# A change to a kernel

A Trainium2 kernel in Tile. Each change is traced through the code before it is run; then its result is given, and at the end why.

## The inputs

From the reference program:

~~~python
D_MODEL = 1024
BATCH = 1
SEQ = 1024
DEPTH = 2
HEAD_DIM = 64
ROT_DIM = HEAD_DIM // 4
ROPE_THETA = 500000.0
A_HEADS = (D_MODEL // 2) // (2 * HEAD_DIM)
B_HEADS = (D_MODEL // 2) // HEAD_DIM
KV_LORA = D_MODEL // 4
IDX_HEADS = 4
IDX_DIM = 64
TOPK_MAX = 256
QBLOCK = 128
C_WIDTH = D_MODEL // 2
CONV_W = 3
POOL_WINDOWS = (2, 4, 8, 16)
POOL_WIDTH = D_MODEL // 2
POOL_GROUP = POOL_WIDTH // len(POOL_WINDOWS)
MEM_LEN = 256
X_HEADS = 4
X_HEAD_DIM = D_MODEL // 8
D_FF = 4 * D_MODEL
EPS = 1e-6
N_EVEN = (DEPTH + 1) // 2
N_ODD = DEPTH // 2
EVEN_SPLITS = (A_HEADS * 2 * HEAD_DIM, A_HEADS * 2 * HEAD_DIM, A_HEADS * 2 * HEAD_DIM,
               B_HEADS * HEAD_DIM, KV_LORA, IDX_HEADS * IDX_DIM, IDX_DIM, IDX_HEADS)
EVEN_IN = sum(EVEN_SPLITS)
ODD_SPLITS = (C_WIDTH, C_WIDTH, C_WIDTH, POOL_WIDTH)
ODD_IN = sum(ODD_SPLITS)
kernel_name = 'hybrid_diff_dsa_conv_pool_trunk'
~~~

The reference program's inputs, by name, type and shape:

~~~text
x: float32 [1, 1024, 1024]
mem: float32 [1, 256, 1024]
positions: int32 [1, 1024]
g_mix: float32 [2, 1024]
g_xattn: float32 [2, 1024]
g_mem: float32 [2, 1024]
g_mlp: float32 [2, 1024]
wq_x: float32 [2, 1024, 512]
wkv_x: float32 [2, 1024, 1024]
gq_x: float32 [2, 128]
gk_x: float32 [2, 128]
wo_x: float32 [2, 512, 1024]
w_up: float32 [2, 1024, 4096]
w_down: float32 [2, 4096, 1024]
w_in_e: float32 [1, 1024, 2628]
gq_a: float32 [1, 64]
gk_a: float32 [1, 64]
lam_q1: float32 [1, 64]
lam_k1: float32 [1, 64]
lam_q2: float32 [1, 64]
lam_k2: float32 [1, 64]
g_sub_a: float32 [1, 128]
g_kv_b: float32 [1, 256]
w_kv_up_b: float32 [1, 256, 1024]
gq_b: float32 [1, 64]
gk_b: float32 [1, 64]
g_kidx: float32 [1, 64]
w_out_e: float32 [1, 1024, 1024]
w_in_o: float32 [1, 1024, 2048]
conv_w: float32 [1, 3, 512]
w_pool: float32 [1, 4, 128, 128]
pool_scale: float32 [1, 512]
w_out_o: float32 [1, 1024, 1024]
~~~

## The kernel

This version passes the check below. Parts that the changes do not touch are left out, as marked.

~~~python
from contextlib import ExitStack
import numpy as np
import concourse.bass as bass
import concourse.tile as tile
from concourse import mybir
from concourse.masks import make_identity
F32 = mybir.dt.float32
F32R = mybir.dt.float32r
BF = mybir.dt.bfloat16
I32 = mybir.dt.int32
AF = mybir.ActivationFunctionType
ALU = mybir.AluOpType
AX = mybir.AxisListType
PSUM = bass.MemoryType.PSUM
DRAM = bass.MemoryType.DRAM
P = 128
D = 1024
S = 1024
NC = D // P
NT = S // P
HW_ = 512
EPS = 1e-6
TOPK = 256
NEG = -1e30
BIG = 3.0e38
LAM_INIT = 0.8 - 0.6 * float(np.exp(-0.3 * 0))
INV = [float(v) for v in (np.float32(500000.0) ** (-np.arange(0, 16, 2, dtype=np.float32) / np.float32(16.0))).astype(np.float32)]
# ... lines 28 to 34 stand in the diff
         w_pool, pool_scale, w_out_o, out, dbg=None):
    nc = tc.nc
    act = nc.scalar.activation
    V = nc.vector
    G = nc.gpsimd
# ... lines 40 to 46 stand in the diff
        return st.enter_context(tc.tile_pool(name=name, bufs=bufs, **kw))
    cp = pool("const")
    dr = pool("dram", DRAM)
# ... lines 50 to 55 stand in the diff
    G.memset(ones_d, 1.0 / D)
    ones_h = cp.tile([P, P], F32, name="ones_h")
    G.memset(ones_h, 1.0 / P)
    epst = cp.tile([P, 1], F32, name="epst")
    G.memset(epst, EPS)
    grow = cp.tile([P, P], F32, name="grow")
    G.memset(grow, 0.0)
    gat = {}
    row = 0
    for nm, ap in (("g_mix", g_mix), ("g_xattn", g_xattn), ("g_mem", g_mem), ("g_mlp", g_mlp),
                   ("conv_w", conv_w.rearrange("o i c -> (o i) c")), ("pool_scale", pool_scale),
                   ("gq_x", gq_x), ("gk_x", gk_x), ("g_kv_b", g_kv_b), ("g_sub_a", g_sub_a)):
        v = ap.rearrange("l (c p) -> (l c) p", p=P)
        n = v.shape[0]
        nc.scalar.dma_start(grow[row:row + n, :], v)
        gat[nm] = row
        row += n
    gcol = cp.tile([P, P], F32, name="gcol")
# ... lines 74 to 83 stand in the diff
    def zero(o, like):
        V.tensor_scalar(o, like, BIG, 0.0, op0=ALU.is_gt, op1=ALU.mult)
    def mm3(ps, a, b, first, last):
        (aH, aL), (bH, bL) = a, b
        nc.tensor.matmul(ps, aH, bH, start=first, stop=False)
        nc.tensor.matmul(ps, aH, bL, start=False, stop=False)
        nc.tensor.matmul(ps, aL, bH, start=False, stop=last)
    def newton(o, v, y, t, eps):
        V.scalar_tensor_tensor(t, v, eps, y, op0=ALU.add, op1=ALU.mult)
        V.scalar_tensor_tensor(t, t, -0.5, y, op0=ALU.mult, op1=ALU.mult)
        V.scalar_tensor_tensor(o, t, 1.5, y, op0=ALU.add, op1=ALU.mult)
    def rsqrt(o, ms, y, t, scale=1.0):
        if scale != 1.0:
            V.tensor_scalar(ms, ms, scale, None, op0=ALU.mult)
        act(y, ms, AF.Ln, bias=epst)
# ... lines 99 to 116 stand in the diff
    def kcols(w, c0, n):
        return w.rearrange("(c p) n -> p c n", p=P)[:, :, c0:c0 + n]
    att = ExitStack()
    ap_ = pool("att", st=att)
    bias = ap_.tile([P, EOFF[NT]], BF, name="bias")
    fq = ap_.tile([P, NT, 16], F32, name="fq")
    nfq = ap_.tile([P, NT, 16], F32, name="nfq")
    fk = ap_.tile([P, NT, 16], F32, name="fk")
    lam = ap_.tile([P, 1], F32, name="lam")
    tri = ap_.tile([P, 256], BF, name="tri")
    identb = ap_.tile([P, P], BF, name="identb")
    V.tensor_copy(identb, ident)
    G.memset(tri, 0.0)
    G.affine_select(tri[:, :P], tri[:, :P], pattern=[[-1, P]], compare_op=ALU.is_ge, fill=NEG, base=0,
                    channel_multiplier=1)
    G.memset(tri[:, P:], NEG)
    V.tensor_copy(bias[:, 0:256], tri)
    G.memset(bias[:, 256:384], 0.0)
    V.tensor_copy(bias[:, 384:512], tri[:, :P])
    p1 = ExitStack()
    lp = pool("p1", st=p1)
    opp = pool("op1", st=p1)
    psp = pool("ps1", PSUM, st=p1)
    wunit = mk_w(p1, 4)
    def mm(name):
        return psp.tile([P, 512], F32, name=name, tag="mm", bufs=8)
    def op(name):
        return opp.tile([P, HW_], F32R, name=name, tag="op", bufs=32)
    def tmp(name, dt=F32):
        return lp.tile([P, 512], dt, name=name, tag="tmp", bufs=4)
    def sm(name, shape):
        return lp.tile(shape, F32, name=name, tag=name)
    xs = []
    for t in range(NT):
# ... lines 151 to 159 stand in the diff
    ssq = sm("ssq", [P, NT])
    r = sm("r", [P, NT])
    r16 = sm("r16", [P, NT])
# ... lines 163 to 175 stand in the diff
                nc.tensor.transpose(ps[:, i * P:(i + 1) * P], xs[4 * hf + i][:, c * P:(c + 1) * P], ident)
            H, L = op("xgH"), op("xgL")
# ... lines 178 to 213 stand in the diff
        return t_
    gqa = grow_bc(gq_a, 64, "gqa")
    gka = grow_bc(gk_a, 64, "gka")
    gqb = grow_bc(gq_b, 64, "gqb")
    gkb = grow_bc(gk_b, 64, "gkb")
    gki = grow_bc(g_kidx, 64, "gki")
    l1 = grow_bc(lam_q1, 64, "l1", tag="qky", bufs=4)
    l2 = grow_bc(lam_k1, 64, "l2", tag="qky", bufs=4)
    l3 = grow_bc(lam_q2, 64, "l3", tag="qky", bufs=4)
    l4 = grow_bc(lam_k2, 64, "l4", tag="qky", bufs=4)
    le = sm("le", [P, 2])
    V.tensor_mul(l1, l1, l2)
    V.tensor_mul(l3, l3, l4)
    V.tensor_reduce(le[:, 0:1], l1, axis=AX.X, op=ALU.add)
    V.tensor_reduce(le[:, 1:2], l3, axis=AX.X, op=ALU.add)
    act(le, le, AF.Exp)
    V.tensor_sub(lam, le[:, 0:1], le[:, 1:2])
    V.tensor_scalar(lam, lam, LAM_INIT, None, op0=ALU.add)
    def rope(E, v, t0, nt, nh, tag):
        co = cosT[:, t0:t0 + nt, None, :].to_broadcast([P, nt, nh, 8])
        si = sinT[:, t0:t0 + nt, None, :].to_broadcast([P, nt, nh, 8])
        a, b = v[:, :, :, 0:8], v[:, :, :, 8:16]
        sh = [P, nt, nh, 8]
        n = nt * nh * 8
        if n > 64:
            ts_ = [tmp("rp")[:, :n] for i in range(4)]
        else:
            ts_ = [lp.tile([P, n], F32, name=f"rp{i}", tag=f"rp{i}", bufs=2) for i in range(4)]
        ts_ = [z.rearrange("p (a b c) -> p a b c", a=nt, b=nh) for z in ts_]
        E.tensor_mul(ts_[0], a, co)
        E.tensor_mul(ts_[1], b, si)
        E.tensor_mul(ts_[2], b, co)
        E.tensor_mul(ts_[3], a, si)
# ... lines 247 to 474 stand in the diff
                for i in range(2):
                    nc.tensor.transpose(ps[:, (2 * d_ + i) * P:(2 * d_ + i + 1) * P],
                                        mnat[i][:, (c + d_) * P:(c + d_ + 1) * P], ident)
            H, L = op("mH"), op("mL")
            for d_ in range(2):
# ... lines 480 to 503 stand in the diff
                    H, L = mo[c]
                    sl = slice(i * P, (i + 1) * P)
                    mm3(ps, (H[:, sl], L[:, sl]), (w[c // 4][0][:, c % 4, :], w[c // 4][1][:, c % 4, :]),
                        c == 0, c == NC - 1)
# ... lines 508 to 513 stand in the diff
    p2 = ExitStack()
    up = pool("p2", st=p2)
    psp2 = pool("ps2", PSUM, st=p2)
    def pm2(name):
        return psp2.tile([P, 512], F32, name=name, tag="mm", bufs=4)
    mix = []
    for u in range(8):
        isA = u < 4
# ... lines 522 to 534 stand in the diff
        G.tensor_sub(qs[:, :, :, 64:128], qv, qs[:, :, :, 0:64].bitcast(F32))
        V.tensor_copy(qs[:, :, :, 128:192], qs[:, :, :, 0:64].bitcast(F32))
        kv_ = kt.rearrange("p t (h e) -> p t h e", h=2)
        G.tensor_mul(kv_, kv_, fk[:, :, 2 * u:2 * u + 2][:, :, :, None].to_broadcast([P, NT, 2, 64]))
        ks = up.tile([P, NT, 2, 128], F32R, name="ks", tag="stk", bufs=1)
        act(ks[:, :, :, 0:64], kv_, AF.Copy)
        G.tensor_sub(ks[:, :, :, 64:128], kv_, ks[:, :, :, 0:64].bitcast(F32))
        qT = up.tile([P, NT, 4, P], F32R, name="qT", tag="qT", bufs=2)
        kT = up.tile([P, 2, S], F32R, name="kT", tag="kT", bufs=2)
        for g in range(4):
            ps = pm2("ktp")
            for c in range(2):
                for i in range(2):
                    nc.tensor.transpose(ps[:, (2 * c + i) * P:(2 * c + i + 1) * P],
                                        ks[:, 2 * g + i, c, :].bitcast(F32), ident)
            V.tensor_copy(kT[:, :, 256 * g:256 * g + 256], ps.rearrange("p (c n) -> p c n", c=2))
        for t in range(NT):
            ps = pm2("qtp")
            for c in range(2):
                for j in range(2):
                    nc.tensor.transpose(ps[:, (2 * c + j) * P:(2 * c + j + 1) * P],
                                        qs[:, t, c, 64 * j:64 * j + 128].bitcast(F32), ident)
            act(qT[:, t].rearrange("p a b -> p (a b)"), ps, AF.Copy)
        if isA:
            vH = up.tile([P, NT, P], F32R, name="vH", tag="vH", bufs=2)
            vL = up.tile([P, NT, P], F32R, name="vL", tag="vL", bufs=2)
            act(vH, vt, AF.Copy)
            G.tensor_sub(vL, vt, vH.bitcast(F32))
        else:
            vH = up.tile([P, NT, 4, 64], F32R, name="vHb", tag="vH", bufs=2)
            vL = up.tile([P, NT, 4, 64], F32R, name="vLb", tag="vL", bufs=2)
            vv = vt.rearrange("p t (h e) -> p t h e", h=2)
# ... lines 567 to 571 left out
        for j in range(4):
            nh = 1 if isA else 2
            PT = []
            for h in range(nh):
                pair = []
                for nm in ("PH", "PL"):
                    t_ = up.tile([P, NT, 256], F32R, name=nm, tag="PT", bufs=4)
# ... lines 579 to 581 left out
            for t in (2 * j, 2 * j + 1):
                ext = EXT[t]
# ... lines 584 to 588 left out
                for c in range(2):
                    ps = psp2.tile([P, 1024], F32, name="lg", tag="lg", bufs=2)
                    for k0 in range(0, ext, 512):
                        kn = min(512, ext - k0)
# ... lines 593 to 604 left out
                    if isA:
                        V.tensor_reduce(mx[:, c:c + 1], ps[:, :ext], axis=AX.X, op=ALU.max)
                        src = ps
                    else:
                        V.tensor_tensor_reduce(pt[:, :ext], ps[:, :ext], bias[:, EOFF[t]:EOFF[t] + ext],
                                               op0=ALU.add, op1=ALU.max, scale=1.0, scalar=-3e38,
                                               accum_out=mx[:, c:c + 1])
                        src = pt
                    hd = 2 * u + c
                    V.tensor_mul(nb[:, c:c + 1], mx[:, c:c + 1], nfq[:, t, hd:hd + 1])
                    act(pt[:, :ext], src[:, :ext], AF.Exp, bias=nb[:, c:c + 1], scale=fq[:, t, hd:hd + 1],
                        accum_out=su[:, c:c + 1])
# ... lines 617 to 631 left out
                for h, pp in enumerate(heads):
                    for k0 in range(0, t + 1, 4):
                        kn = min(4, t + 1 - k0)
# ... lines 635 to 651 left out
            dst = mx_[:, j * 256:(j + 1) * 256]
            if isA:
                sq = up.tile([P, 256], F32, name="asq", tag="asq", bufs=1)
# ... lines 655 to 659 left out
                t2 = up.tile([P, 256], F32, name="at", tag="at", bufs=1)
# ... lines 661 to 672 left out
    wunit = mk_w(top, 4)
    def mm(name):
        return psp3.tile([P, 512], F32, name=name, tag="mm", bufs=8)
    def op(name):
        return opp3.tile([P, HW_], F32R, name=name, tag="op", bufs=32)
    def tmp(name, dt=F32):
        return lp3.tile([P, 512], dt, name=name, tag="tmp", bufs=5)
    hs = [slice(0, HW_), slice(HW_, S)]
    xT = []
    for c in range(NC):
        t_ = xp.tile([P, S], F32, name=f"xT{c}")
        nc.sync.dma_start(t_, xTd[c])
        xT.append(t_)
    class Stage:
# ... lines 687 to 691 left out
        def chunk(self, hf, c):
            src = xT[c][:, hs[hf]]
# ... lines 694 to 721 left out
        for hf in range(2):
# ... lines 723 to 731 left out
    for hf in range(2):
# ... lines 733 to 740 left out
    def cross(l, s, nxt):
        ph = ExitStack()
# ... lines 743 to 753 left out
        scale = float(P) ** -0.5
        wq = [wunit(kcols(wq_x[l], h * P, P), NC, P, "wq") for h in range(4)]
        o = [[None] * 4 for _ in range(2)]
        for hf in range(2):
# ... lines 758 to 774 left out
            PT = [[(op("PH"), op("PL")) for _ in range(2)] for _ in range(4)] if False else None
            PT = [[None, None] for _ in range(4)]
# ... lines 777 to 860 left out
    G.iota(rec, pattern=[[1, 16]], base=1, channel_multiplier=0, allow_small_or_imprecise_dtypes=True)
# ... lines 862 to 867 left out
        for hf in range(2):
# ... lines 869 to 922 left out
        for hf in range(2):
# ... lines 924 to 949 left out
        ps = mm("fin")
# ... lines 951 to 962 left out
def kernel(**inputs):
# ... lines 964 to 967 left out
    for name in _INS:
        a = np.ascontiguousarray(inputs[name])
        arrays[f"in_{name}_dram"] = a
        args.append(nc.dram_tensor(f"in_{name}_dram", a.shape, mybir.dt.from_np(a.dtype), kind="ExternalInput").ap())
    args.append(nc.dram_tensor("out_0_dram", (1, S, D), F32, kind="ExternalOutput").ap())
# ... lines 973 to 976 left out
~~~

## The check

Each version is built for the chip and then run in the instruction-level simulator with its race detector on. The run must end, and the outputs must be finite and agree with the reference within bounds. A version can fail by a data race, a semaphore race, a deadlock, NaN or inf, wrong values, a read of memory that it has not written, or a refusal by the build. The simulator fills memory that was never written with NaN and refuses most reads of bytes that still belong to an earlier tile. Tile gives a tile its slot at its first write; tiles of one tag take their slots in the order in which the code first writes them, while other ready work may be reordered; a deadlock over slots is found when the kernel is built.

## Change 1, to the kernel above

~~~diff
--- before.py
+++ after.py
@@ -28,7 +28,17 @@
 EXT = [max(256, (t + 1) * P) for t in range(NT)]
 EOFF = [sum(EXT[:t]) for t in range(NT + 1)]
 SOFF = [sum(EXT[2:t]) for t in range(2, NT + 1)]
-HALF_PI = float(np.pi / 2)
+def drain(gen):
+    for _ in gen:
+        pass
+def weave(side, filler, each=None):
+    for want in side:
+        want = want if each is None else each
+        while want > 0:
+            v = next(filler, None)
+            if v is None:
+                break
+            want -= v
 def body(tc, x, mem, positions, g_mix, g_xattn, g_mem, g_mlp, wq_x, wkv_x, gq_x, gk_x,
          wo_x, w_up, w_down, w_in_e, gq_a, gk_a, lam_q1, lam_k1, lam_q2, lam_k2,
          g_sub_a, g_kv_b, w_kv_up_b, gq_b, gk_b, g_kidx, w_out_e, w_in_o, conv_w,
@@ -40,7 +50,7 @@
     dbg = dbg or {}
     def tap(name, ap):
         if name in dbg:
-            nc.sync.dma_start(dbg[name], ap)
+            nc.gpsimd.dma_start(dbg[name], ap)
     top = ExitStack()
     def pool(name, space=None, st=top, bufs=1):
         kw = {} if space is None else dict(space=space)
@@ -50,6 +60,7 @@
     auxp = pool("aux")
     def aux(name, dt=F32):
         return auxp.tile([P, 1040], dt, name=name, tag="aux", bufs=8)
+    nc.scalar.preload_act_table_set("natural_log_exp_and_others")
     ident = cp.tile([P, P], F32, name="ident")
     make_identity(nc, ident)
     ones_d = cp.tile([P, P], F32, name="ones_d")
@@ -74,10 +85,10 @@
     def gc(nm, i):
         j = gat[nm] + i
         return gcol[:, j:j + 1]
-    def split(src, H, L, scale=None):
+    def split(src, H, L, scale=None, E=None):
         if scale is None:
             act(H, src, AF.Copy)
-            V.tensor_sub(L, src, H.bitcast(F32))
+            (E or V).tensor_sub(L, src, H.bitcast(F32))
         else:
             act(H, src, AF.Copy, scale=scale)
             V.scalar_tensor_tensor(L, src, scale, H.bitcast(F32), op0=ALU.mult, op1=ALU.subtract)
@@ -99,18 +110,16 @@
         act(y, y, AF.Exp, scale=-0.5)
         newton(o, ms, y, t, EPS)
     xTd = dr.tile([NC, P, S], F32, name="xTd")
-    qd = dr.tile([S, D], F32, name="qd")
-    kd = dr.tile([S, D], F32, name="kd")
-    vd = dr.tile([S, D], F32, name="vd")
+    qkvd = dr.tile([S, 8, 3, P], F32, name="qkvd")
     mkvd = dr.tile([2, 2, P, 1024], F32, name="mkvd")
     def mk_w(st, n):
         wp = pool("wp", st=st)
-        def wunit(src, a, b, name):
+        def wunit(src, a, b, name, E=None):
             raw = wp.tile([P, 1024], F32, name=name + "r", tag="wr", bufs=2)
             nc.sync.dma_start(raw[:, :a * b].rearrange("p (a b) -> p a b", a=a), src)
             H = wp.tile([P, 1024], F32R, name=name + "h", tag="wh", bufs=n)
             L = wp.tile([P, 1024], F32R, name=name + "l", tag="wl", bufs=n)
-            split(raw[:, :a * b], H[:, :a * b], L[:, :a * b])
+            split(raw[:, :a * b], H[:, :a * b], L[:, :a * b], E=E)
             return (H[:, :a * b].rearrange("p (a b) -> p a b", a=a),
                     L[:, :a * b].rearrange("p (a b) -> p a b", a=a))
         return wunit
@@ -151,9 +160,9 @@
         xt = aux(f"x{t}")
         nc.sync.dma_start(xt[:, :D], x[0, t * P:(t + 1) * P, :])
         xs.append(xt)
-    widx = []
-    for i, (k0, k1) in enumerate(((0, 3), (3, 6), (6, 8))):
-        widx.append(wunit(kcols(w_in_e[0], 2304, 324)[:, k0:k1, :], k1 - k0, 324, f"wi{i}"))
+        if t == 3:
+            widx = [wunit(kcols(w_in_e[0], 2304, 324)[:, k0:k1, :], k1 - k0, 324, "wi", V)
+                    for k0, k1 in ((0, 3), (3, 6), (6, 8))]
     pg = mm("pg")
     nc.tensor.transpose(pg[:, :P], grow, ident)
     V.tensor_copy(gcol, pg[:, :P])
@@ -163,13 +172,7 @@
     ry = sm("ry", [P, NT])
     rt = sm("rt", [P, NT])
     xg = [[None] * NC for _ in range(2)]
-    for hf in range(2):
-        for t in range(4 * hf, 4 * hf + 4):
-            jk = lp.tile([P, 1024], BF, name="junk", tag="junk", bufs=1)
-            act(jk, xs[t][:, :D], AF.Square, accum_out=ssq[:, t:t + 1])
-        sl = slice(4 * hf, 4 * hf + 4)
-        rsqrt(r[:, sl], ssq[:, sl], ry[:, sl], rt[:, sl], 1.0 / D)
-        V.tensor_scalar(r16[:, sl], r[:, sl], 1.0 / 16.0, None, op0=ALU.mult)
+    def prep_x(hf):
         for c in range(NC):
             ps = mm("xtp")
             for i in range(4):
@@ -178,36 +181,59 @@
             split(ps, H, L, gc("g_mix", c))
             xg[hf][c] = (H, L)
             xc = tmp("xc")
-            V.tensor_copy(xc, ps)
-            nc.scalar.dma_start(xTd[c, :, hf * HW_:(hf + 1) * HW_], xc)
+            if c % 2:
+                V.tensor_copy(xc, ps)
+            else:
+                act(xc, ps, AF.Copy)
+            nc.sync.dma_start(xTd[c, :, hf * HW_:(hf + 1) * HW_], xc)
+            yield 0.5
+    def stat_x(hf):
+        for t in range(4 * hf, 4 * hf + 4):
+            jk = lp.tile([P, 1024], BF, name="junk", tag="junk", bufs=1)
+            act(jk, xs[t][:, :D], AF.Square, accum_out=ssq[:, t:t + 1])
+        sl = slice(4 * hf, 4 * hf + 4)
+        rsqrt(r[:, sl], ssq[:, sl], ry[:, sl], rt[:, sl], 1.0 / D)
+        V.tensor_scalar(r16[:, sl], r[:, sl], 1.0 / 16.0, None, op0=ALU.mult)
+    drain(prep_x(0))
+    stat_x(0)
     cosT = lp.tile([P, NT, 8], F32, name="cosT")
     sinT = lp.tile([P, NT, 8], F32, name="sinT")
     posi = lp.tile([P, NT], I32, name="posi")
     nc.scalar.dma_start(posi, positions.rearrange("o (t p) -> p (o t)", p=P))
     posf = sm("posf", [P, NT])
     V.tensor_copy(posf, posi)
-    ang = sm("ang", [P, NT, 8])
+    ang = lp.tile([P, NT, 8], F32, name="ang", tag="qky", bufs=4)
     for i in range(8):
         V.tensor_scalar(ang[:, :, i], posf, INV[i], None, op0=ALU.mult)
-    nn = sm("nn", [P, NT, 8])
-    rr = sm("rr", [P, NT, 8])
+    nn = lp.tile([P, NT, 8], F32, name="nn", tag="qky", bufs=4)
+    rr = lp.tile([P, NT, 8], F32, name="rr", tag="qky", bufs=4)
     c1, c2 = 6.25, 17.0 / 512.0
     rest = 2 * np.pi - c1 - c2
     c3 = float(np.round(rest * 2 ** 22) / 2 ** 22)
     c4 = float(np.float32(rest - c3))
     MAGIC = 12582912.0
-    for tb, off, ph in ((sinT, 0.0, 0.0), (cosT, 0.25, HALF_PI)):
-        V.tensor_scalar(nn, ang, float(1 / (2 * np.pi)), off, op0=ALU.mult, op1=ALU.add)
-        V.tensor_scalar(nn, nn, MAGIC, None, op0=ALU.add)
-        V.tensor_scalar(nn, nn, MAGIC, None, op0=ALU.subtract)
-        V.scalar_tensor_tensor(rr, nn, -c1, ang, op0=ALU.mult, op1=ALU.add)
-        V.scalar_tensor_tensor(rr, nn, -c2, rr, op0=ALU.mult, op1=ALU.add)
-        V.scalar_tensor_tensor(rr, nn, -c3, rr, op0=ALU.mult, op1=ALU.add)
-        V.scalar_tensor_tensor(rr, nn, -c4, rr, op0=ALU.mult, op1=ALU.add)
-        if ph:
-            V.tensor_scalar(rr, rr, ph, None, op0=ALU.add)
-        V.tensor_scalar(rr, rr, 3.1415925, -3.1415925, op0=ALU.min, op1=ALU.max)
-        act(tb, rr, AF.Sin)
+    V.tensor_scalar(nn, ang, float(1 / (2 * np.pi)), None, op0=ALU.mult)
+    V.tensor_scalar(nn, nn, MAGIC, None, op0=ALU.add)
+    V.tensor_scalar(nn, nn, MAGIC, None, op0=ALU.subtract)
+    for cc, src in ((c1, ang), (c2, rr), (c3, rr), (c4, rr)):
+        V.scalar_tensor_tensor(rr, nn, -cc, src, op0=ALU.mult, op1=ALU.add)
+    V.tensor_scalar(rr, rr, 0.5, None, op0=ALU.mult)
+    r2 = lp.tile([P, NT, 8], F32, name="r2", tag="qky", bufs=4)
+    V.tensor_mul(r2, rr, rr)
+    def horner(o, cs):
+        V.tensor_scalar(o, r2, cs[-1], cs[-2], op0=ALU.mult, op1=ALU.add)
+        for cc in cs[-3::-1]:
+            V.tensor_mul(o, o, r2)
+            V.tensor_scalar(o, o, cc, None, op0=ALU.add)
+    fac = [1.0]
+    for i in range(1, 16):
+        fac.append(fac[-1] * i)
+    horner(nn, [(-1.0) ** i / fac[2 * i + 1] for i in range(7)])
+    V.tensor_mul(nn, nn, rr)
+    horner(rr, [(-1.0) ** i / fac[2 * i] for i in range(8)])
+    V.scalar_tensor_tensor(sinT, nn, 2.0, rr, op0=ALU.mult, op1=ALU.mult)
+    V.scalar_tensor_tensor(cosT, nn, -2.0, nn, op0=ALU.mult, op1=ALU.mult)
+    V.tensor_scalar(cosT, cosT, 1.0, None, op0=ALU.add)
     def grow_bc(ap, n, nm, **kw):
         t_ = lp.tile([P, n], F32, name=nm, **kw)
         nc.scalar.dma_start(t_, ap.to_broadcast([P, n]))
@@ -247,228 +273,310 @@
         E.tensor_sub(a, ts_[0], ts_[1])
         E.tensor_add(b, ts_[2], ts_[3])
     idxs = lp.tile([P, NT, 324], F32, name="idxs")
-    for t in range(NT):
-        ps = mm("pidx")
-        hf, i = divmod(t, 4)
-        for c in range(NC):
-            H, L = xg[hf][c]
-            wH, wL = widx[c // 3]
+    def idx_proj(ts_):
+        for t in ts_:
+            ps = mm("pidx")
+            hf, i = divmod(t, 4)
             sl = slice(i * P, (i + 1) * P)
-            mm3(ps[:, :324], (H[:, sl], L[:, sl]), (wH[:, c % 3, :], wL[:, c % 3, :]), c == 0, c == NC - 1)
-        act(idxs[:, t, :320], ps[:, :320], AF.Copy, scale=r[:, t:t + 1])
-        act(idxs[:, t, 320:324], ps[:, 320:324], AF.Copy, scale=r16[:, t:t + 1])
-    kiv = idxs[:, :, 256:320]
-    ksq = tmp("ksq").rearrange("p (a b) -> p a b", a=NT)
-    act(ksq, kiv, AF.Square)
-    kms = sm("kms", [P, NT])
+            for c in range(NC):
+                H, L = xg[hf][c]
+                wH, wL = widx[c // 3]
+                mm3(ps[:, :324], (H[:, sl], L[:, sl]), (wH[:, c % 3, :], wL[:, c % 3, :]), c == 0, c == NC - 1)
+            act(idxs[:, t, :320], ps[:, :320], AF.Copy, scale=r[:, t:t + 1])
+            act(idxs[:, t, 320:324], ps[:, 320:324], AF.Copy, scale=r16[:, t:t + 1])
+            yield 3.3
+    px = prep_x(1)
+    next(px)
+    weave(px, idx_proj(range(4)), 1.65)
+    stat_x(1)
+    ki_ms = sm("kms", [P, NT])
     kf = sm("kf", [P, NT])
-    V.tensor_reduce(kms, ksq, axis=AX.X, op=ALU.add)
-    rsqrt(kf, kms, ry, rt, 1.0 / 64)
-    V.tensor_mul(kiv, kiv, kf[:, :, None].to_broadcast([P, NT, 64]))
-    V.tensor_mul(kiv, kiv, gki[:, None, :].to_broadcast([P, NT, 64]))
-    rope(V, idxs[:, :, :320].rearrange("p t (h e) -> p t h e", e=64), 0, NT, 5, "i")
-    tap("idxs", idxs)
     kis = aux("kis", F32R)[:, :1024].rearrange("p (t e) -> p t e", t=NT)
-    act(kis[:, :, :64], kiv, AF.Copy)
-    V.tensor_sub(kis[:, :, 64:], kiv, kis[:, :, :64].bitcast(F32))
     kiT = aux("kiT", F32R)
-    for g in range(2):
+    def idx_fin(hf):
+        sl = slice(4 * hf, 4 * hf + 4)
+        kiv = idxs[:, sl, 256:320]
+        ksq = tmp("ksq")[:, :256].rearrange("p (a b) -> p a b", a=4)
+        act(ksq, kiv, AF.Square)
+        V.tensor_reduce(ki_ms[:, sl], ksq, axis=AX.X, op=ALU.add)
+        rsqrt(kf[:, sl], ki_ms[:, sl], ry[:, sl], rt[:, sl], 1.0 / 64)
+        V.tensor_mul(kiv, kiv, kf[:, sl, None].to_broadcast([P, 4, 64]))
+        V.tensor_mul(kiv, kiv, gki[:, None, :].to_broadcast([P, 4, 64]))
+        rope(V, idxs[:, sl, :320].rearrange("p t (h e) -> p t h e", e=64), 4 * hf, 4, 5, "i")
+        act(kis[:, sl, :64], kiv, AF.Copy)
+        V.tensor_sub(kis[:, sl, 64:], kiv, kis[:, sl, :64].bitcast(F32))
+    def kit(hf):
         ps = mm("kitp")
         for i in range(4):
-            nc.tensor.transpose(ps[:, i * P:(i + 1) * P], kis[:, 4 * g + i, :].bitcast(F32), ident)
-        V.tensor_copy(kiT[:, g * 512:(g + 1) * 512], ps)
+            nc.tensor.transpose(ps[:, i * P:(i + 1) * P], kis[:, 4 * hf + i, :].bitcast(F32), ident)
+        V.tensor_copy(kiT[:, hf * 512:(hf + 1) * 512], ps)
+    ip = idx_proj(range(4, 8))
+    next(ip)
+    idx_fin(0)
+    next(ip)
+    next(ip)
+    kit(0)
+    next(ip)
+    idx_fin(1)
+    tap("idxs", idxs)
     isc = lp.tile([P, SOFF[-1]], F32, name="isc")
     def iview(t):
         return isc[:, SOFF[t - 2]:SOFF[t - 2] + EXT[t]]
-    for t in range(2, NT):
-        qs = lp.tile([P, 4, 192], F32R, name="qis", tag="qis", bufs=2)
-        qv = idxs[:, t, :256].rearrange("p (h e) -> p h e", h=4)
-        act(qs[:, :, 0:64], qv, AF.Copy)
-        V.tensor_sub(qs[:, :, 64:128], qv, qs[:, :, 0:64].bitcast(F32))
-        act(qs[:, :, 128:192], qv, AF.Copy)
-        qT = aux("qiT", F32R)
-        for j in range(2):
-            ps = mm("qitp")
-            for h in range(4):
-                nc.tensor.transpose(ps[:, h * P:(h + 1) * P], qs[:, h, 64 * j:64 * j + 128].bitcast(F32), ident)
-            V.tensor_copy(qT[:, j * 512:(j + 1) * 512], ps)
-        ext = EXT[t]
-        for k0 in range(0, ext, 512):
-            kn = min(512, ext - k0)
-            m0 = min(k0, ext - 256) if kn < 256 else k0
-            mn = max(kn, 256)
-            dst = iview(t)[:, k0:k0 + kn]
-            for h in range(4):
-                ps = mm("isc")
-                for j in range(2):
-                    nc.tensor.matmul(ps[:, :mn], qT[:, j * 512 + h * P:j * 512 + (h + 1) * P], kiT[:, m0:m0 + mn],
-                                     start=j == 0, stop=j == 1)
-                rl = tmp("rl")
-                act(rl[:, :kn], ps[:, k0 - m0:k0 - m0 + kn], AF.Relu)
-                wi = idxs[:, t, 320 + h:321 + h]
-                if h == 0:
-                    V.tensor_scalar(dst, rl[:, :kn], wi, None, op0=ALU.mult)
-                else:
-                    V.scalar_tensor_tensor(dst, rl[:, :kn], wi, dst, op0=ALU.mult, op1=ALU.add)
-        dg = iview(t)[:, t * P:(t + 1) * P]
-        G.affine_select(dg, dg, pattern=[[-1, P]], compare_op=ALU.is_ge, fill=-BIG, base=0, channel_multiplier=1)
-    tap("isc", isc)
     NS = NT - 2
-    junk = lp.tile([P, 1024], BF, name="junk", tag="junk", bufs=1)
     cnt = sm("cnt", [P, NS])
     krow = sm("krow", [P, NS])
     sgn = sm("sgn", [P, NS])
     kext = sm("kext", [P, NS])
-    for i in range(NS):
-        G.memset(kext[:, i:i + 1], float(EXT[i + 2] - TOPK + 1 - TOPK))
-        V.tensor_scalar(junk[:, :EXT[i + 2]], iview(i + 2), 0.0, None, op0=ALU.is_ge, op1=ALU.add,
-                        accum_out=cnt[:, i:i + 1])
-    V.tensor_scalar(sgn, cnt, float(TOPK), None, op0=ALU.is_lt)
-    V.tensor_mul(krow, sgn, kext)
-    V.tensor_scalar(krow, krow, float(TOPK), None, op0=ALU.add)
-    V.tensor_scalar(sgn, sgn, -2.0, 1.0, op0=ALU.mult, op1=ALU.add)
-    for i in range(NS):
-        V.tensor_scalar(iview(i + 2), iview(i + 2), sgn[:, i:i + 1], None, op0=ALU.mult)
     bits = lp.tile([P, NS], I32, name="bits")
     cand = lp.tile([P, NS], I32, name="cand")
     keep = lp.tile([P, NS], I32, name="keep")
+    need = sm("need", [P, NS])
+    xthr = sm("xthr", [P, NS])
     G.memset(bits, 0)
-    for b in range(30, -1, -1):
-        V.tensor_scalar(cand, bits, 1 << b, None, op0=ALU.bitwise_or)
+    for i in range(NS):
+        G.memset(kext[:, i:i + 1], float(EXT[i + 2] - TOPK + 1 - TOPK))
+    def jnk():
+        return lp.tile([P, 1024], BF, name="junk", tag="junk", bufs=1)
+    DV = [i for i in range(NS) if i % 2]
+    AC = [i for i in range(NS) if i % 2 == 0]
+    COL = {i: k for k, i in enumerate(DV + AC)}
+    ND = len(DV)
+    jact = lp.tile([P, 896], BF, name="jact")
+    kact = sm("kact", [P, NS])
+    def topk():
+        qTs = {}
+        def q_prep(t):
+            qs = lp.tile([P, 4, 192], F32R, name="qis", tag="qis", bufs=2)
+            qv = idxs[:, t, :256].rearrange("p (h e) -> p h e", h=4)
+            act(qs[:, :, 0:64], qv, AF.Copy)
+            V.tensor_sub(qs[:, :, 64:128], qv, qs[:, :, 0:64].bitcast(F32))
+            act(qs[:, :, 128:192], qv, AF.Copy)
+            qTs[t] = (qs, aux("qiT", F32R))
+        def q_tr(t):
+            qs, qT = qTs[t]
+            for j in range(2):
+                ps = mm("qitp")
+                for h in range(4):
+                    nc.tensor.transpose(ps[:, h * P:(h + 1) * P], qs[:, h, 64 * j:64 * j + 128].bitcast(F32), ident)
+                if j:
+                    V.tensor_copy(qT[:, j * 512:(j + 1) * 512], ps)
+                else:
+                    act(qT[:, j * 512:(j + 1) * 512], ps, AF.Copy)
+        q_prep(2)
+        q_prep(3)
+        yield 1.
+        kit(1)
+        q_tr(2)
+        yield 1.
+        for t in range(2, NT):
+            i = t - 2
+            qs, qT = qTs[t]
+            ext = EXT[t]
+            for k0 in range(0, ext, 512):
+                kn = min(512, ext - k0)
+                m0 = min(k0, ext - 256) if kn < 256 else k0
+                mn = max(kn, 256)
+                dst = iview(t)[:, k0:k0 + kn]
+                for h in range(4):
+                    ps = mm("isc")
+                    for j in range(2):
+                        nc.tensor.matmul(ps[:, :mn], qT[:, j * 512 + h * P:j * 512 + (h + 1) * P],
+                                         kiT[:, m0:m0 + mn], start=j == 0, stop=j == 1)
+                    rl = tmp("rl")
+                    act(rl[:, :kn], ps[:, k0 - m0:k0 - m0 + kn], AF.Relu)
+                    wi = idxs[:, t, 320 + h:321 + h]
+                    if h == 0:
+                        V.tensor_scalar(dst, rl[:, :kn], wi, None, op0=ALU.mult)
+                    else:
+                        V.scalar_tensor_tensor(dst, rl[:, :kn], wi, dst, op0=ALU.mult, op1=ALU.add)
+                    if h == 1 and k0 == 0:
+                        if t + 1 < NT:
+                            q_tr(t + 1)
+                        if t + 2 < NT:
+                            q_prep(t + 2)
+                    yield 0.6
+            dg = iview(t)[:, t * P:(t + 1) * P]
+            G.affine_select(dg, dg, pattern=[[-1, P]], compare_op=ALU.is_ge, fill=-BIG / 3, base=0,
+                            channel_multiplier=1)
+        tap("isc", isc)
+        yield 1.
         for i in range(NS):
-            V.tensor_scalar(junk[:, :EXT[i + 2]], iview(i + 2), cand[:, i:i + 1].bitcast(F32), None,
-                            op0=ALU.is_ge, op1=ALU.add, accum_out=cnt[:, i:i + 1])
-        V.tensor_tensor(keep, cnt, krow, op=ALU.is_ge)
-        V.copy_predicated(bits, keep, cand)
-    thr = bits.bitcast(F32)
-    V.tensor_scalar(krow, sgn, -0.5, 0.5, op0=ALU.mult, op1=ALU.add)
-    need = sm("need", [P, NS])
-    onesr = ap_.tile([P, 1], F32, name="onesr")
-    for i in range(NS):
-        t = i + 2
-        ext = EXT[t]
-        v = iview(t)
-        th = thr[:, i:i + 1]
-        V.tensor_scalar(v, v, sgn[:, i:i + 1], None, op0=ALU.mult)
-    xthr = sm("xthr", [P, NS])
-    V.tensor_mul(xthr, thr, sgn)
-    for i in range(NS):
-        t = i + 2
-        ext = EXT[t]
-        v = iview(t)
-        th = xthr[:, i:i + 1]
-        gt = aux("gt")[:, :ext]
-        eq = aux("eq")[:, :ext]
-        cu = aux("cu")[:, :ext]
-        V.tensor_scalar(gt, v, th, None, op0=ALU.is_gt, op1=ALU.add, accum_out=cnt[:, i:i + 1])
-        V.tensor_scalar(need[:, i:i + 1], cnt[:, i:i + 1], -1.0, float(TOPK), op0=ALU.mult, op1=ALU.add)
-        V.tensor_scalar(eq, v, th, None, op0=ALU.is_equal)
-        V.tensor_tensor_scan(cu, eq, eq, 0.0, op0=ALU.add, op1=ALU.bypass)
-        V.scalar_tensor_tensor(eq, cu, need[:, i:i + 1], eq, op0=ALU.is_le, op1=ALU.mult)
-        V.scalar_tensor_tensor(gt, gt, -1.0, eq, op0=ALU.add, op1=ALU.add)
-        V.tensor_scalar(bias[:, EOFF[t]:EOFF[t] + ext], gt, -NEG, None, op0=ALU.mult)
-    tap("bias", bias)
-    def proj(c0, name, evac):
-        w = [wunit(kcols(w_in_e[0], c0, 256)[:, 4 * i:4 * i + 4, :], 4, 256, name + str(i)) for i in range(2)]
+            c = COL[i]
+            V.tensor_scalar(jnk()[:, :EXT[i + 2]], iview(i + 2), 0.0, None, op0=ALU.is_ge, op1=ALU.add,
+                            accum_out=cnt[:, c:c + 1])
+            G.memset(kext[:, c:c + 1], float(EXT[i + 2] - 2 * TOPK + 1))
+            G.memset(kact[:, c:c + 1], float(EXT[i + 2] + 1))
+            yield 1.
+        V.tensor_scalar(sgn, cnt, float(TOPK), None, op0=ALU.is_lt)
+        V.tensor_mul(krow, sgn, kext)
+        V.tensor_scalar(krow, krow, float(TOPK), None, op0=ALU.add)
+        V.tensor_scalar(sgn, sgn, -2.0, 1.0, op0=ALU.mult, op1=ALU.add)
+        V.scalar_tensor_tensor(kact, krow, -2.0, kact, op0=ALU.mult, op1=ALU.add)
+        for i in range(NS):
+            c = COL[i]
+            E = G if i % 2 else V
+            E.tensor_scalar(iview(i + 2), iview(i + 2), sgn[:, c:c + 1], 1.0, op0=ALU.mult, op1=ALU.mult)
+            yield 0.6
+        for b in range(30, -1, -1):
+            V.tensor_scalar(cand, bits, 1 << b, None, op0=ALU.bitwise_or)
+            cf_ = cand.bitcast(F32)
+            for i in AC:
+                c = COL[i]
+                act(jact[:, :EXT[i + 2]], iview(i + 2), AF.Sign, scale=-1.0, bias=cf_[:, c:c + 1],
+                    accum_out=cnt[:, c:c + 1])
+            for i in DV:
+                c = COL[i]
+                V.tensor_scalar(jnk()[:, :EXT[i + 2]], iview(i + 2), cf_[:, c:c + 1], None,
+                                op0=ALU.is_ge, op1=ALU.add, accum_out=cnt[:, c:c + 1])
+            yield 3.2
+            V.tensor_tensor(keep[:, :ND], cnt[:, :ND], krow[:, :ND], op=ALU.is_ge)
+            V.tensor_tensor(keep[:, ND:], cnt[:, ND:], kact[:, ND:], op=ALU.is_le)
+            V.copy_predicated(bits, keep, cand)
+        thr = bits.bitcast(F32)
+        for i in AC:
+            c = COL[i]
+            t = i + 2
+            ext = EXT[t]
+            far = aux("far")[:, :ext]
+            V.tensor_scalar(far, iview(t), thr[:, c:c + 1], BIG, op0=ALU.is_lt, op1=ALU.mult)
+            V.tensor_tensor_reduce(far, far, iview(t), op0=ALU.add, op1=ALU.min, scale=1.0, scalar=BIG,
+                                   accum_out=xthr[:, c:c + 1])
+            yield 1.5
+        V.tensor_copy(xthr[:, :ND], thr[:, :ND])
+        V.tensor_mul(xthr, xthr, sgn)
+        for i in range(NS):
+            t = i + 2
+            c = COL[i]
+            ext = EXT[t]
+            v = iview(t)
+            E = G if i % 2 else V
+            E.tensor_scalar(v, v, sgn[:, c:c + 1], 1.0, op0=ALU.mult, op1=ALU.mult)
+            yield 0.6
+        for i in range(NS):
+            t = i + 2
+            c = COL[i]
+            ext = EXT[t]
+            v = iview(t)
+            th = xthr[:, c:c + 1]
+            gt = aux("gt")[:, :ext]
+            eq = aux("eq")[:, :ext]
+            cu = aux("cu")[:, :ext]
+            V.tensor_scalar(gt, v, th, None, op0=ALU.is_gt, op1=ALU.add, accum_out=cnt[:, c:c + 1])
+            V.tensor_scalar(eq, v, th, None, op0=ALU.is_equal)
+            V.tensor_tensor_scan(cu, eq, eq, 0.0, op0=ALU.add, op1=ALU.bypass)
+            yield 1.5
+            V.tensor_scalar(need[:, c:c + 1], cnt[:, c:c + 1], -1.0, float(TOPK), op0=ALU.mult, op1=ALU.add)
+            V.scalar_tensor_tensor(eq, cu, need[:, c:c + 1], eq, op0=ALU.is_le, op1=ALU.mult)
+            V.scalar_tensor_tensor(gt, gt, -1.0, eq, op0=ALU.add, op1=ALU.add)
+            yield 1.5
+            act(bias[:, EOFF[t]:EOFF[t] + ext], gt, AF.Copy, scale=-NEG)
+            yield 0.5
+        tap("bias", bias)
+    def w_in(c0, name):
+        return lambda: [wunit(kcols(w_in_e[0], c0, 256)[:, 4 * i:4 * i + 4, :], 4, 256, name, G) for i in range(2)]
+    def proj(w, name, evac):
         for t in range(NT):
             hf, i = divmod(t, 4)
             sl = slice(i * P, (i + 1) * P)
-            ps = mm(name + "p")[:, :256]
+            ps = mm(name)[:, :256]
             for c in range(NC):
                 H, L = xg[hf][c]
                 wH, wL = w[c // 4]
                 mm3(ps, (H[:, sl], L[:, sl]), (wH[:, c % 4, :], wL[:, c % 4, :]), c == 0, c == NC - 1)
             evac(ps, t)
+            yield 2.6
     my = sm("my", [P, NT, 4])
     mt = sm("mt", [P, NT, 4])
     mf = sm("mf", [P, NT, 4])
-    def qk_block(mmf, g, dst, tabs, h0, scl, name):
-        ms = lp.tile([P, NT, 4], F32, name="msq", tag="msq", bufs=2)
-        def evac(ps, t):
-            pv = ps.rearrange("p (h e) -> p h e", h=4)
-            sq = lp.tile([P, 4, 64], F32, name="sq", tag="sq", bufs=2)
-            if scl:
-                act(sq, pv, AF.Square, scale=r[:, t:t + 1])
-            else:
-                act(sq, pv, AF.Square)
-            V.tensor_reduce(ms[:, t, :], sq, axis=AX.X, op=ALU.add)
-            y = lp.tile([P, 4, 64], F32, name="qky", tag="qky", bufs=4)
-            V.tensor_mul(y, pv, g[:, None, :].to_broadcast([P, 4, 64]))
-            rope(G, y[:, None, :, :], t, 1, 4, "q")
-            nc.scalar.dma_start(dst[t * P:(t + 1) * P, h0 * 64:h0 * 64 + 256],
-                                y.rearrange("p h e -> p (h e)"))
-        mmf(evac)
-        rsqrt(mf, ms, my, mt, 1.0 / 64)
-        for tab, k in tabs:
-            if scl:
-                V.scalar_tensor_tensor(tab[:, :, h0:h0 + 4], mf, k, r[:, :, None].to_broadcast([P, NT, 4]),
-                                       op0=ALU.mult, op1=ALU.mult)
-            else:
-                V.tensor_scalar(tab[:, :, h0:h0 + 4], mf, k, None, op0=ALU.mult)
-    def v_evac(c0, scl):
-        def evac(ps, t):
-            y = lp.tile([P, 256], F32, name="vy", tag="qky", bufs=4)
-            if scl:
-                act(y, ps, AF.Copy, scale=r[:, t:t + 1])
-            else:
-                act(y, ps, AF.Copy)
-            nc.scalar.dma_start(vd[t * P:(t + 1) * P, c0:c0 + 256], y)
-        return evac
-    QT = [(fq, 0.125), (nfq, -0.125)]
-    KT = [(fk, 1.0)]
-    for u in range(2):
-        qk_block(lambda ev: proj(u * 256, f"qa{u}", ev), gqa, qd, QT, 4 * u, True, f"qa{u}")
-        qk_block(lambda ev: proj(512 + u * 256, f"ka{u}", ev), gka, kd, KT, 4 * u, True, f"ka{u}")
-        proj(1024 + u * 256, f"va{u}", v_evac(256 * u, True))
-    ckH = [aux(f"ckH{i}", F32R) for i in range(2)]
-    ckL = [aux(f"ckL{i}", F32R) for i in range(2)]
+    def qk_block(mmf, g, j, tabs, h0, scl):
+        def run(w):
+            ms = lp.tile([P, NT, 4], F32, name="msq", tag="msq", bufs=2)
+            def evac(ps, t):
+                pv = ps.rearrange("p (h e) -> p h e", h=4)
+                sq = lp.tile([P, 4, 64], F32, name="sq", tag="sq", bufs=2)
+                if scl:
+                    act(sq, pv, AF.Square, scale=r[:, t:t + 1])
+                else:
+                    act(sq, pv, AF.Square)
+                y = lp.tile([P, 4, 64], F32, name="qky", tag="qky", bufs=4)
+                V.tensor_mul(y, pv, g[:, None, :].to_broadcast([P, 4, 64]))
+                V.tensor_reduce(ms[:, t, :], sq, axis=AX.X, op=ALU.add)
+                rope(G, y[:, None, :, :], t, 1, 4, "q")
+                nc.scalar.dma_start(qkvd[t * P:(t + 1) * P, h0 // 2:h0 // 2 + 2, j, :],
+                                    y.rearrange("p (a b) e -> p a (b e)", a=2))
+            yield from mmf(w, evac)
+            rsqrt(mf, ms, my, mt, 1.0 / 64)
+            for tab, k in tabs:
+                if scl:
+                    V.scalar_tensor_tensor(tab[:, :, h0:h0 + 4], mf, k, r[:, :, None].to_broadcast([P, NT, 4]),
+                                           op0=ALU.mult, op1=ALU.mult)
+                else:
+                    V.tensor_scalar(tab[:, :, h0:h0 + 4], mf, k, None, op0=ALU.mult)
+        return run
+    def v_block(mmf, u0, scl):
+        def run(w):
+            def evac(ps, t):
+                y = lp.tile([P, 256], F32, name="vy", tag="qky", bufs=4)
+                if scl:
+                    act(y, ps, AF.Copy, scale=r[:, t:t + 1])
+                else:
+                    act(y, ps, AF.Copy)
+                nc.scalar.dma_start(qkvd[t * P:(t + 1) * P, u0:u0 + 2, 2, :],
+                                    y.rearrange("p (a b) -> p a b", a=2))
+            yield from mmf(w, evac)
+        return run
     cms = sm("cms", [P, NT])
     cf = sm("cf", [P, NT])
     cy = sm("cy", [P, NT])
     ct = sm("ct", [P, NT])
-    def ck_evac(ps, t):
-        ck = lp.tile([P, 256], F32, name="ck", tag="ck", bufs=2)
-        act(ck, ps, AF.Copy, scale=r[:, t:t + 1])
-        jk = lp.tile([P, 256], F32, name="ckj", tag="sq", bufs=2)
-        act(jk, ck, AF.Square, accum_out=cms[:, t:t + 1])
-        sl = slice(t, t + 1)
-        rsqrt(cf[:, sl], cms[:, sl], cy[:, sl], ct[:, sl], 1.0 / 256)
-        V.tensor_scalar(ck, ck, cf[:, sl], None, op0=ALU.mult)
-        ps2 = mm("cktp")
-        for j in range(2):
-            nc.tensor.transpose(ps2[:, j * P:(j + 1) * P], ck[:, j * P:(j + 1) * P], ident)
-        for j in range(2):
-            split(ps2[:, j * P:(j + 1) * P], ckH[j][:, t * P:(t + 1) * P],
-                  ckL[j][:, t * P:(t + 1) * P], gc("g_kv_b", j))
-    proj(2048, "ck", ck_evac)
-    for u in range(2):
-        qk_block(lambda ev: proj(1536 + u * 256, f"qb{u}", ev), gqb, qd, QT, 8 + 4 * u, True, f"qb{u}")
-    def kvproj(c0, name):
-        def f(evac):
-            w = wunit(w_kv_up_b[0].rearrange("(c p) n -> p c n", p=P)[:, :, c0:c0 + 256], 2, 256, name)
-            for t in range(NT):
-                sl = slice(t * P, (t + 1) * P)
-                ps = mm(name + "p")[:, :256]
-                for j in range(2):
-                    mm3(ps, (ckH[j][:, sl], ckL[j][:, sl]),
-                        (w[0][:, j, :], w[1][:, j, :]), j == 0, j == 1)
-                evac(ps, t)
-        return f
-    for u in range(2):
-        qk_block(kvproj(u * 256, f"kb{u}"), gkb, kd, KT, 8 + 4 * u, False, f"kb{u}")
-        kvproj(512 + u * 256, f"vb{u}")(v_evac(512 + 256 * u, False))
+    ckT = []
+    def ck_block(w):
+        ckT.extend([(aux(f"ckH{i}", F32R), aux(f"ckL{i}", F32R)) for i in range(2)])
+        todo = []
+        def ck_tr():
+            t, ck = todo.pop(0)
+            ps2 = mm("cktp")
+            for j in range(2):
+                nc.tensor.transpose(ps2[:, j * P:(j + 1) * P], ck[:, j * P:(j + 1) * P], ident)
+            for j in range(2):
+                split(ps2[:, j * P:(j + 1) * P], ckT[j][0][:, t * P:(t + 1) * P],
+                      ckT[j][1][:, t * P:(t + 1) * P], gc("g_kv_b", j))
+        def evac(ps, t):
+            ck = lp.tile([P, 256], F32, name="ck", tag="ck", bufs=2)
+            act(ck, ps, AF.Copy, scale=r[:, t:t + 1])
+            jk = lp.tile([P, 256], F32, name="ckj", tag="sq", bufs=2)
+            act(jk, ck, AF.Square, accum_out=cms[:, t:t + 1])
+            sl = slice(t, t + 1)
+            rsqrt(cf[:, sl], cms[:, sl], cy[:, sl], ct[:, sl], 1.0 / 256)
+            V.tensor_scalar(ck, ck, cf[:, sl], None, op0=ALU.mult)
+            todo.append((t, ck))
+            if t:
+                ck_tr()
+        yield from proj(w, "pck", evac)
+        ck_tr()
+    def w_kv(c0, name):
+        return lambda: wunit(w_kv_up_b[0].rearrange("(c p) n -> p c n", p=P)[:, :, c0:c0 + 256], 2, 256, name, G)
+    def kvproj(w, evac):
+        for t in range(NT):
+            sl = slice(t * P, (t + 1) * P)
+            ps = mm("pkv")[:, :256]
+            for j in range(2):
+                mm3(ps, (ckT[j][0][:, sl], ckT[j][1][:, sl]), (w[0][:, j, :], w[1][:, j, :]), j == 0, j == 1)
+            evac(ps, t)
+            yield 0.65
     mnat = []
-    for i in range(2):
-        mt_ = aux(f"mem{i}")
-        nc.sync.dma_start(mt_[:, :D], mem[0, i * P:(i + 1) * P, :])
-        jk = lp.tile([P, 1024], BF, name="junk", tag="junk", bufs=1)
-        act(jk, mt_[:, :D], AF.Square, accum_out=cms[:, i:i + 1])
-        mnat.append(mt_)
-    rsqrt(cf[:, 0:2], cms[:, 0:2], cy[:, 0:2], ct[:, 0:2], 1.0 / D)
-    for i in range(2):
-        V.tensor_scalar(mnat[i][:, :D], mnat[i][:, :D], cf[:, i:i + 1], None, op0=ALU.mult)
-    for l in range(2):
-        mo = []
+    def mem_load():
+        for i in range(2):
+            mt_ = aux(f"mem{i}")
+            nc.sync.dma_start(mt_[:, :D], mem[0, i * P:(i + 1) * P, :])
+            act(jnk(), mt_[:, :D], AF.Square, accum_out=cms[:, i:i + 1])
+            mnat.append(mt_)
+        rsqrt(cf[:, 0:2], cms[:, 0:2], cy[:, 0:2], ct[:, 0:2], 1.0 / D)
+        for i in range(2):
+            V.tensor_scalar(mnat[i][:, :D], mnat[i][:, :D], cf[:, i:i + 1], None, op0=ALU.mult)
+    mos = [[], []]
+    def mem_tr(l):
+        mo = mos[l]
         for c in range(0, NC, 2):
             ps = mm("memtp")
             for d_ in range(2):
@@ -480,24 +588,45 @@
                 s_ = slice(256 * d_, 256 * d_ + 256)
                 split(ps[:, s_], H[:, s_], L[:, s_], gc("g_mem", l * NC + c + d_))
                 mo.append((H[:, s_], L[:, s_]))
-        for h in range(4):
-            w = wunit(kcols(wkv_x[l], h * P, P), NC, P, "wk")
+    def w_mk(l, h):
+        return lambda: wunit(kcols(wkv_x[l], h * P, P), NC, P, "wk", G)
+    def w_mv(l, n):
+        return lambda: [wunit(kcols(wkv_x[l], 512 + n * 256, 256)[:, 4 * i:4 * i + 4, :], 4, 256, "wv", G)
+                        for i in range(2)]
+    mtail = []
+    def mk_block(l, h):
+        def run(w):
+            if h == 0 and l == 0:
+                mem_load()
+                mem_tr(0)
+            mo = mos[l]
             ps = mm("mk")[:, :256]
             for c in range(NC):
                 mm3(ps, (w[0][:, c, :], w[1][:, c, :]), mo[c], c == 0, c == NC - 1)
-            kk = tmp("mkk")[:, :256]
-            sq = tmp("mks")[:, :256]
+            kk = lp.tile([P, 256], F32, name="mkk", tag="qky", bufs=4)
+            sq = lp.tile([P, 256], F32, name="mks", tag="qky", bufs=4)
             act(kk, ps, AF.Copy)
             act(sq, ps, AF.Square)
-            pm = mm("mkm")[:, :256]
-            nc.tensor.matmul(pm, ones_h, sq, start=True, stop=True)
-            y = tmp("mky")[:, :256]
-            t2 = tmp("mkt")[:, :256]
-            rsqrt(sq, pm, y, t2)
-            V.scalar_tensor_tensor(kk, kk, gc("gk_x", l), sq, op0=ALU.mult, op1=ALU.mult)
-            nc.scalar.dma_start(mkvd[l, 0, :, h * 256:(h + 1) * 256], kk)
-        for n in range(2):
-            w = [wunit(kcols(wkv_x[l], 512 + n * 256, 256)[:, 4 * i:4 * i + 4, :], 4, 256, "wv") for i in range(2)]
+            def tail():
+                pm = mm("mkm")[:, :256]
+                nc.tensor.matmul(pm, ones_h, sq, start=True, stop=True)
+                y = tmp("mky")[:, :256]
+                t2 = tmp("mkt")[:, :256]
+                rsqrt(sq, pm, y, t2)
+                V.scalar_tensor_tensor(kk, kk, gc("gk_x", l), sq, op0=ALU.mult, op1=ALU.mult)
+                nc.scalar.dma_start(mkvd[l, 0, :, h * 256:(h + 1) * 256], kk)
+            while mtail:
+                mtail.pop(0)()
+            mtail.append(tail)
+            yield 2.6
+        return run
+    def mv_block(l, n):
+        def run(w):
+            while mtail:
+                mtail.pop(0)()
+            if n == 1 and l == 0:
+                mem_tr(1)
+            mo = mos[l]
             for i in range(2):
                 ps = mm("mv")[:, :256]
                 for c in range(NC):
@@ -508,6 +637,37 @@
                 vv = tmp("mvv")[:, :256]
                 act(vv, ps, AF.Copy)
                 nc.scalar.dma_start(mkvd[l, 1, :, i * 512 + n * 256:i * 512 + (n + 1) * 256], vv)
+                yield 2.6
+        return run
+    QT = [(fq, 0.125), (nfq, -0.125)]
+    KT = [(fk, 1.0)]
+    def pj(name):
+        return lambda w, ev: proj(w, name, ev)
+    blocks = []
+    for u in range(2):
+        blocks += [(w_in(u * 256, "qa"), qk_block(pj("pqa"), gqa, 0, QT, 4 * u, True)),
+                   (w_in(512 + u * 256, "ka"), qk_block(pj("pka"), gka, 1, KT, 4 * u, True)),
+                   (w_in(1024 + u * 256, "va"), v_block(pj("pva"), 2 * u, True))]
+    blocks += [(w_in(2048, "ck"), ck_block)]
+    for u in range(2):
+        blocks += [(w_in(1536 + u * 256, "qb"), qk_block(pj("pqb"), gqb, 0, QT, 8 + 4 * u, True))]
+    for u in range(2):
+        blocks += [(w_kv(u * 256, "kb"), qk_block(kvproj, gkb, 1, KT, 8 + 4 * u, False)),
+                   (w_kv(512 + u * 256, "vb"), v_block(kvproj, 4 + 2 * u, False))]
+    for l in range(2):
+        blocks += [(w_mk(l, h), mk_block(l, h)) for h in range(4)]
+        blocks += [(w_mv(l, n), mv_block(l, n)) for n in range(2)]
+    def all_blocks():
+        w = blocks[0][0]()
+        for n, (_, run) in enumerate(blocks):
+            nw = blocks[n + 1][0]() if n + 1 < len(blocks) else None
+            yield from run(w)
+            w = nw
+    ab = all_blocks()
+    weave(topk(), ab)
+    drain(ab)
+    while mtail:
+        mtail.pop(0)()
     tap("fq", fq)
     tap("fk", fk)
     p1.close()
@@ -522,13 +682,13 @@
         mx_ = aux(f"mix{u}")
         mix.append(mx_)
         cs = slice(u * P, (u + 1) * P)
-        def tok(src, nm):
+        def tok(j, nm):
             t_ = up.tile([P, NT, P], F32, name=nm, tag="tok", bufs=2)
-            nc.sync.dma_start(t_, src[:, cs].rearrange("(t p) e -> p t e", p=P))
+            nc.sync.dma_start(t_, qkvd[:, u, j, :].rearrange("(t p) e -> p t e", p=P))
             return t_
-        qt = tok(qd, "qt")
-        kt = tok(kd, "kt")
-        vt = tok(vd, "vt")
+        qt = tok(0, "qt")
+        kt = tok(1, "kt")
+        vt = tok(2, "vt")
         qs = up.tile([P, NT, 2, 192], F32R, name="qs", tag="stg", bufs=1)
         qv = qt.rearrange("p t (h e) -> p t h e", h=2)
         act(qs[:, :, :, 0:64], qv, AF.Copy)
~~~

### Trace

1. Hunks in order.
- `HALF_PI` goes; `drain` and `weave` come.
- `tap` moves to gpsimd (only with `dbg`).
- A preload of the activation set is added; `split` and `wunit` take an engine `E`.
- `qd`, `kd`, `vd` become `qkvd` `[S, 8, 3, P]`.
- `widx` loads move into the x loop at t == 3.
- `prep_x` and `stat_x` are separated; tags `mm`, `op`, `tmp`, `junk`.
- Sin and cos become polynomials in tag `qky`.
- The index projection goes in halves, woven with `prep_x(1)`.
- `topk()` is a generator; half the counts go to ScalarE through `Sign`; new `jact`, `kact`, `COL`.
- Projections, ck, kv and memory blocks become generators with one block of weight prefetch.
- `tok` reads `qkvd`.

2. Driver counts. `prep_x(1)` yields 8 times. `next(px)` takes one and `weave` sees 7, each with want 1.65, one filler trip of 3.3. `idx_proj(range(4))` has 4 trips, so all run. It needs `r[:, t]` for t 0..3, written by `stat_x(0)`, and `xg[0]`, filled by `drain(prep_x(0))`. Tiles 4..7 follow through four `next(ip)` calls, after `px` is exhausted and `stat_x(1)` is done. `idx_fin(0)` reads idxs 0..3; `idx_fin(1)` comes after the fourth `next(ip)`. Every score has its writer.

3. Does a block stay undone after `weave(topk(), ab)`? The overshoot of a want is not carried over. Before the bit loop there are 2 + 40 + 1 + 6 + 6 = 55 yields, one 2.6 trip each. That covers the six q/k/v blocks (48 trips) and 7 of ck. Each bit yields 3.2: two 2.6 trips, or five 0.65 trips. One ck trip and 16 qb trips take about 9 bits, 32 kv trips about 7, 16 memory trips about 8: inside 31. `drain(ab)` would take any rest, so code after the last yield, such as the final `ck_tr()` and `rsqrt(mf, ...)`, also runs.

4. Can a slot cycle form in `aux`, bufs=8? x0..x7 fill it. `kis` is first written in `idx_fin(0)`, after `stat_x(1)` has read the last x. `kiT` and the `qiT` tiles follow; `qiT` is first written at `q_tr`, with t and t+1 live. `ckT` (4) is first written at call 50, in the loop that multiplies `iview` by `sgn`. `mem0` and `mem1` come after the kv blocks, the last readers of `ckT`. `far`, `gt`, `eq`, `cu` come after the bit loop, when `ab` is already exhausted. Live tiles never exceed 8 in program order.

5. Other tags. `wh`/`wl` bufs=4: `widx` holds 3 until t = 7, before `topk`. Then `nw` (2) beside the current block (2) makes 4, and the earlier block was fully read. `op` bufs=32: `xg` fills all 32; `mem_tr(0)` takes 8 after qb, the last reader of `xg`, and `mem_tr(1)` 8 more. `qis` bufs=2: `q_prep(2)`, `q_prep(3)`; `q_tr(3)` precedes `q_prep(4)`. `ck` bufs=2: `ck(t)` beside the pending `ck(t-1)`. No `mm` tile is held over a yield.

6. Is `qky` bufs=4 enough for the delayed tail? mk h=0 writes kk, sq; h=1 writes kk, sq, four live; then the h=0 tail pops and frees two before h=2. `mv_block` pops the last tail. ang, nn, rr, r2 are four, all dead before l1. Exactly enough.

7. Space. Per partition, small tiles rounded to 32 bytes: const 2656; att 11808 (onesr gone); aux 8·4160 = 33280; wp 10·4096 = 40960; op 65536. In lp: tmp 8192, isc 4224·4 = 16896, idxs 10368, qis 6144, qky 4096, sq and ck 4096, junk 2048, jact 1792, the rest 4224, together 57856. Total 212096. The Trainium skill's SBUF page leaves about 208 KiB, about 212,800 bytes: about 700 to spare. Net growth is jact 1792 plus kact 32, less ang, nn, rr 768 and onesr 32: 1024. It fits, narrowly.

8. Does the `Sign` count choose the same threshold? The sum is S = L − G, with L values below cand, G above, E equal. n = G + E and S = ext − 2n + E. The test is S ≤ ext + 1 − 2k. E = 0 gives n ≥ k − 1/2, E = 1 gives n ≥ k: both exact. With E ≥ 2 it can reject the tie value and land on the pattern below. Then `far` adds BIG to values below thr and takes the minimum, which returns the tie value. Masked entries are ∓1e38; 3e38 − 1e38 stays finite, the purpose of `-BIG / 3`. In the flipped case k = ext − 255 exceeds the masked count, at most ext − 257, so the threshold is real data.

9. Columns. DV = 1, 3, 5 map to 0..2 and AC = 0, 2, 4 to 3..5. `cnt`, `kext`, `kact`, `sgn`, `xthr`, `need` all use c. `kext` is first set by i, then rewritten by c before the multiply. The largest AC extent is EXT[6] = 896, the width of `jact`.

10. Trigonometry. rr in [−π, π] is halved. Seven sine terms leave about 7e-10 at π/2, eight cosine terms less. `horner(rr, ...)` reads only `r2`, after `nn` was multiplied by the old rr. 2sc and 1 − 2s² are right. `fac` has 16 entries; 14 is the largest index used.

11. DRAM layout. h0 = 4u writes units 2u, 2u+1; h0 = 8 + 4u writes 4+2u, 5+2u; V uses `2 * u` and `4 + 2 * u`. `tok` reads `qkvd[:, u, j, :]` with q, k, v = 0, 1, 2: every element has a writer.

12. Engines. New GpSimd work (weight `tensor_sub`, `tensor_scalar` on `iview`) touches SBUF only, so the PSUM rule of the Trainium skill's PSUM page holds; `tensor_mul(y, pv, g...)` has one PSUM input. `Sign` takes a `[P,1]` fp32 view as bias. The Trainium skill does not say whether the preloaded set holds `Sign`, but its ScalarE page describes loads placed before every activation that needs one.

13. Forecast: no fault follows from the printed lines. The riskiest places are the about 700 bytes of spare SBUF and the `Sign` count with ties, closed by the `tensor_tensor_reduce` into `xthr`. The version should pass.

Verdict before the run: it passes the check (chance of passing: 82 in 100).

### Result

The version passed the check.

## Why change 1 passed

A near version deadlocked:

~~~text
DeadlockException: Deadlock detected!
Tile mky_5015 (needed by I-5017, InstActivation from kernel.py::109) is waiting for a slot of tag 'tmp' of pool 'p1' (bufs=4); all of that tag's slots are held by mkk_4961, mkk_5009, mks_4962, mks_5010.
Tile wkh_5229 (needed by I-5231, InstActivation from kernel.py::90) is waiting for a slot of tag 'wh' of pool 'wp' (bufs=4); all of that tag's slots are held by wvh_5085, wvh_5091, wvh_5137, wvh_5143.
Tile wkr_5394 (needed by I-5395, InstDMACopy from kernel.py::119) is waiting for a slot of tag 'wr' of pool 'wp' (bufs=2); all of that tag's slots are held by wkr_5227, wkr_5346.
[cut]
~~~

From that version to this one:

~~~diff
--- before.py
+++ after.py
@@ -51,5 +51,5 @@
     def tap(name, ap):
         if name in dbg:
-            nc.sync.dma_start(dbg[name], ap)
+            nc.gpsimd.dma_start(dbg[name], ap)
     top = ExitStack()
     def pool(name, space=None, st=top, bufs=1):
@@ -397,5 +397,5 @@
                     yield 0.6
             dg = iview(t)[:, t * P:(t + 1) * P]
-            G.affine_select(dg, dg, pattern=[[-1, P]], compare_op=ALU.is_ge, fill=-BIG, base=0,
+            G.affine_select(dg, dg, pattern=[[-1, P]], compare_op=ALU.is_ge, fill=-BIG / 3, base=0,
                             channel_multiplier=1)
         tap("isc", isc)
@@ -604,6 +604,6 @@
             for c in range(NC):
                 mm3(ps, (w[0][:, c, :], w[1][:, c, :]), mo[c], c == 0, c == NC - 1)
-            kk = tmp("mkk")[:, :256]
-            sq = tmp("mks")[:, :256]
+            kk = lp.tile([P, 256], F32, name="mkk", tag="qky", bufs=4)
+            sq = lp.tile([P, 256], F32, name="mks", tag="qky", bufs=4)
             act(kk, ps, AF.Copy)
             act(sq, ps, AF.Square)
~~~

`mk_block` writes `kk` and `sq` before it pops the previous head's tail, and that tail still reads the previous pair. While a tail popped in `mk_block` runs, four such tiles are therefore live. Passing code puts them under `tag="qky", bufs=4`: heads 0 and 1 fill exactly four slots. The head-0 tail takes its own `y` and `t2` from `tmp` (bufs=4), so it needs no slot held by a waiting pair. Once it has run, head 0's pair is free before head 2 writes, and `mv_block` pops the last tail.

The near version took `kk` and `sq` from `tmp`. Its message shows that: `mky_5015` waits for `tmp`, whose four slots are held by `mkk_4961`, `mkk_5009`, `mks_4962` and `mks_5010`. The older pair is released only after the older tail, which needs `mky`. The newer pair is released only by a tail issued still later. The cycle closes. The waits on `wh` and `wr` are likely consequences, since prefetched weights stand behind the blocked work.

The deciding rule comes from the slot rule under "The check" and from the message: tiles of one tag get slots in the order of their first writes, and a slot frees only after its tile's last access. Nothing reached a chip in the near version.

The trace in hindsight. The forecast was right. Step 6 decided it: it counted four live `qky` tiles and placed the pop before head 2. It did not count `mky` and `mkt` in `tmp`, the tag on which the near version stopped.

Step 8 is false in "3e38 − 1e38 stays finite, the purpose of `-BIG / 3`". With `-BIG` the sum would be 3e38 − 3e38 = 0, also finite. The smaller fill keeps the masked sum at 2e38, so that it cannot become the minimum written to `xthr`.

Step 7 recounts to 212096 bytes, about 700 under about 212,800, and the build accepted it. The pass shows, for the simulator, that `Sign` runs after the preload; whether the preloaded set holds `Sign`, which step 12 left open, it does not show. Whether the test data held ties with E ≥ 2 is not shown.

To carry over. When a block's tail is deferred past the next block's first writes, count per tag the tiles held by both blocks together with the tiles the tail must still allocate; the tail must not need a slot that only its own completion, or a later tail's, releases.
